# A change to a kernel

A Trainium2 kernel in Tile. Each change is traced through the code before it is run; then its result is given, and at the end why.

## The inputs

From the reference program:

~~~python
D_MODEL = 1024
BATCH = 1
SEQ = 1024
DEPTH = 1
DEC_BATCH = 1
DEC_SEQ = 512
PAST_LEN = 128
MIX_WIDTH = D_MODEL
MLA_HEADS = 8
QK_NOPE = 64
QK_ROPE = 32
V_HEAD = 64
MLA_WIDTH = MLA_HEADS * V_HEAD
Q_LORA = 256
KV_LORA = 256
FNET_GROUPS = 4
FNET_WIDTH = MIX_WIDTH - MLA_WIDTH
FNET_GROUP_DIM = FNET_WIDTH // FNET_GROUPS
IN_COLS = Q_LORA + KV_LORA + QK_ROPE + FNET_WIDTH
D_FF = 2816
CONV_W = 3
ROPE_THETA = 10000.0
RMS_EPS = 1e-6
Q_BLOCK = 128
ATTN_SCALE = 1.0 / math.sqrt(QK_NOPE + QK_ROPE)
kernel_name = "hybrid_mla_fnet_convffn_encoder"
_drawn_inputs = setup_inputs
def setup_inputs(seed: int = 0) -> dict:
    key = jax.random.key(seed)
    ks = jax.random.split(key, 20)
    f32 = jnp.float32
    def nrm(k, shape, fan_in):
        return jax.random.normal(k, shape, f32) * (fan_in ** -0.5)
    def gain(k, dim):
        return 1.0 + 0.02 * jax.random.normal(k, (DEPTH, dim), f32)
    return {
        "x_prompt": jax.random.normal(ks[0], (BATCH, SEQ, D_MODEL), f32),
        "x_sample": jax.random.normal(ks[1], (DEC_BATCH, DEC_SEQ, D_MODEL), f32),
        "g_pre_mix": gain(ks[2], D_MODEL),
        "w_in": nrm(ks[3], (DEPTH, D_MODEL, IN_COLS), D_MODEL),
        "g_q": gain(ks[4], Q_LORA),
        "w_uq": nrm(ks[5], (DEPTH, Q_LORA, MLA_HEADS * (QK_NOPE + QK_ROPE)), Q_LORA),
        "g_kv": gain(ks[6], KV_LORA),
        "w_ukv": nrm(ks[7], (DEPTH, KV_LORA, MLA_HEADS * (QK_NOPE + V_HEAD)), KV_LORA),
        "w_fnet": nrm(ks[8], (DEPTH, FNET_GROUPS, FNET_GROUP_DIM, FNET_GROUP_DIM), FNET_GROUP_DIM),
        "w_out": nrm(ks[9], (DEPTH, MIX_WIDTH, D_MODEL), MIX_WIDTH),
        "g_post_mix": gain(ks[10], D_MODEL),
        "g_pre_ffn": gain(ks[11], D_MODEL),
        "w_gate": nrm(ks[12], (DEPTH, D_MODEL, D_FF), D_MODEL),
        "w_up": nrm(ks[13], (DEPTH, D_MODEL, D_FF), D_MODEL),
        "conv_w": nrm(ks[14], (DEPTH, CONV_W, D_FF), CONV_W),
        "conv_b": 0.01 * jax.random.normal(ks[15], (DEPTH, D_FF), f32),
        "w_down": nrm(ks[16], (DEPTH, D_FF, D_MODEL), D_FF),
        "g_post_ffn": gain(ks[17], D_MODEL),
    }
def setup_inputs(seed=0):
    import zlib
    import numpy as np
    out = dict(_drawn_inputs(seed))
    spreads = {}
    factors = {'g_pre_mix': 3.33,
     'g_q': 8.0,
     'g_kv': 8.0,
     'g_post_mix': 3.536,
     'g_pre_ffn': 3.388,
     'conv_b': 22.834,
     'g_post_ffn': 17.762}
    for name, (base, spread) in spreads.items():
        noise = np.random.default_rng([zlib.crc32(name.encode()), seed]).standard_normal(out[name].shape)
        drawn = base * np.exp(spread * noise) if base else spread * noise
        out[name] = __import__('jax').numpy.asarray(drawn.astype(out[name].dtype))
    for name, factor in factors.items():
        out[name] = (out[name] * factor).astype(out[name].dtype)
    return out
~~~

## The kernel

This version passes the check below. Parts that the changes do not touch are left out, as marked.

~~~python
import math
from contextlib import ExitStack
import concourse.bass as bass
import concourse.tile as tile
from concourse import mybir
from concourse.masks import make_identity
from concourse._compat import with_exitstack
F32 = mybir.dt.float32
F32R = mybir.dt.float32r
AF = mybir.ActivationFunctionType
ALU = mybir.AluOpType
AX = mybir.AxisListType
PSUM = bass.MemoryType.PSUM
DRAM = bass.MemoryType.DRAM
P = 128
D = 1024
KT = D // P
S_LONG = 1024
S_SHORT = 512
HEADS = 8
NOPE = 64
ROPE = 32
LORA = 256
GROUPS = 4
D_FF = 2816
NJ = D_FF // P
EPS = 1e-6
ORDER = (7, 0, 1, 2, 3, 4, 5, 6)
ATTN_SCALE = 1.0 / math.sqrt(NOPE + ROPE)
NPG = 51
# ... lines 31 to 35 left out
def kernel_body(
    ctx: ExitStack,
    tc: tile.TileContext,
    x_prompt, x_sample, g_pre_mix, w_in, g_q, w_uq, g_kv, w_ukv, w_fnet, w_out,
    g_post_mix, g_pre_ffn, w_gate, w_up, conv_w, conv_b, w_down, g_post_ffn,
    t_rope, t_sel, t_dft, t_dft_l, t_dft_s,
    y_prompt, y_sample,
):
    nc = tc.nc
    w_in, w_uq, w_ukv, w_fnet, w_out = w_in[0], w_uq[0], w_ukv[0], w_fnet[0], w_out[0]
    w_gate, w_up, conv_w, w_down = w_gate[0], w_up[0], conv_w[0], w_down[0]
    sb = ctx.enter_context(tc.tile_pool(name="sb", bufs=1))
    psp = ctx.enter_context(tc.tile_pool(name="psp", bufs=1, space=PSUM))
    dr = ctx.enter_context(tc.tile_pool(name="dr", bufs=1, space=DRAM))
    uid = [0]
    def nm(base):
        uid[0] += 1
        return f"{base}_{uid[0]}"
    def pg(shape, dt, base):
        return sb.tile(shape, dt, tag="pg", bufs=NPG, name=nm(base))
    def small(base, n=1, bufs=8):
        return sb.tile([P, n], F32, tag=f"sm_{base}", bufs=bufs, name=nm(base))
    def ps1(base):
        return psp.tile([P, 512], F32, tag="ps", bufs=4, name=nm(base))
    def ps2(base):
        return psp.tile([P, 1024], F32, tag="ps2", bufs=2, name=nm(base))
    def f32(ap):
        return ap.bitcast(F32)
    mm = nc.tensor.matmul
    def load(dst, src):
        nc.sync.dma_start(dst, src)
    def store(dst, src):
        nc.sync.dma_start(dst, src)
    pending = [[], []]
    def store_later(dst, src):
        pending[1].append((dst, src))
    def flush(keep=0):
        pending[0] += pending[1][:0 if keep else len(pending[1])]
        for dst, src in pending[0]:
            store(dst, src)
        pending[:] = [pending[1] if keep else [], []]
    def split(hi, lo, src, lo_eng=None):
        nc.scalar.copy(hi, src)
        (lo_eng or nc.gpsimd).tensor_tensor(out=lo, in0=src, in1=f32(hi), op=ALU.subtract)
    ident = sb.tile([P, P], F32, name="ident")
    make_identity(nc, ident)
    sel = sb.tile([P, P], F32, name="sel")
    mhalf = sb.tile([P, 2], F32, name="mhalf")
    nc.vector.memset(mhalf, -0.5)
    mone = sb.tile([P, 1], F32, name="mone")
    nc.vector.memset(mone, -1.0)
    par = sb.tile([P, P], F32, name="par")
    first_row = {}
    def load_params(col, entries):
        rows = pg([P, P], F32, "parr")
        row = 0
        for keys, ap, n in entries:
            load(rows[row:row + n, :], ap.rearrange("(k p) -> k p", p=P))
            step = n // len(keys)
            for i, key in enumerate(keys):
                first_row[key] = col + row + i * step
            row += n
        return col, row, rows
    def finish_params(col, row, rows):
        pt0 = ps1("pt0")
        nc.tensor.transpose(pt0[:, 0:row], rows[0:row, :], ident[0:row, 0:row])
        nc.vector.tensor_copy(par[:, col:col + row], pt0[:, 0:row])
    def param(key, i):
        c = first_row[key] + i
        return par[:, c:c + 1]
    def rstd(ss, n, cols=1):
        v = small("v", cols)
        nc.vector.tensor_scalar(out=v, in0=ss, scalar1=1.0 / n, scalar2=EPS, op0=ALU.mult, op1=ALU.add)
        r = small("r", cols)
        nc.gpsimd.tensor_tensor(out=r, in0=v, in1=mhalf[:, 0:cols], op=ALU.pow)
        return r
    def transposed_split(blocks, col, gcol, base):
        pt = ps1(base)
        for b in range(4):
            nc.tensor.transpose(pt[:, b * P:(b + 1) * P], blocks[b][:, col:col + P], ident)
        t = pg([P, 2, 512], F32R, base)
        nc.scalar.activation(t[:, 0, :], pt, AF.Copy, scale=gcol)
        nc.vector.scalar_tensor_tensor(out=t[:, 1, :], in0=pt, scalar=gcol, in1=f32(t[:, 0, :]), op0=ALU.mult, op1=ALU.subtract)
        return t
    def seq(x, y, S, tdft, name):
# ... lines 121 to 124 left out
        q.mixT = dr.tile([D, S], F32, name=f"mixT_{name}")
        q.x1 = dr.tile([S, D], F32, name=f"x1_{name}")
# ... lines 127 to 132 left out
    def load_x(q, c, blocks=range(4)):
        xs = []
        for b in blocks:
            t0 = c * 512 + b * P
            xb = pg([P, D], F32, "xb")
            load(xb, q.x[t0:t0 + P, :])
            xs.append(xb)
        return xs
    def norm_x(xs):
        for xb in xs:
            junk = pg([P, D], F32, "junk")
            ss = small("ss")
            nc.scalar.activation(junk, xb, AF.Square, accum_out=ss)
            r = rstd(ss, D)
            nc.vector.tensor_scalar(out=xb, in0=xb, scalar1=r, scalar2=None, op0=ALU.mult)
    def prep_win(w, k, raw, eng):
        hi = pg([P, 1024], F32R, "winh")
        lo = pg([P, 1024], F32R, "winl")
        split(hi, lo, raw, eng)
        w.t.append((hi, lo))
    def load_win(k):
        raw = pg([P, 1024], F32, "winr")
        load(raw[:, 0:512], w_in[k * P:(k + 1) * P, 0:512])
        load(raw[:, 512:1024], w_in[k * P:(k + 1) * P, 544:1056])
        return raw
    def prep_win_kr(w):
        krr = pg([P, KT, 32], F32, "krr")
        load(krr, w_in[:, 512:544].rearrange("(k p) c -> p k c", p=P))
        w.kr = pg([P, KT, P], F32R, "krw")
        nc.scalar.copy(w.kr[:, :, 0:32], krr)
        nc.gpsimd.tensor_tensor(out=w.kr[:, :, 64:96], in0=krr, in1=f32(w.kr[:, :, 0:32]), op=ALU.subtract)
        for o in (0, 64):
            nc.gpsimd.tensor_copy(w.kr[:, :, o + 32:o + 48], f32(w.kr[:, :, o + 16:o + 32]))
            nc.gpsimd.tensor_copy(w.kr[:, :, o + 48:o + 64], f32(w.kr[:, :, o:o + 16]))
    def transpose_blocks(xs, k, bs, t):
        pt = ps1("hT")
        n = len(bs) * P
        for i, b in enumerate(bs):
            nc.tensor.transpose(pt[:, i * P:(i + 1) * P], xs[b][:, k * P:(k + 1) * P], ident)
        s, g = slice(bs[0] * P, bs[0] * P + n), param("pre", k)
        nc.scalar.activation(t[:, 0, s], pt[:, 0:n], AF.Copy, scale=g)
        nc.vector.scalar_tensor_tensor(out=t[:, 1, s], in0=pt[:, 0:n], scalar=g, in1=f32(t[:, 0, s]), op0=ALU.mult, op1=ALU.subtract)
    def transpose_x1(xs, k):
        return transposed_split(xs, k * P, param("pre", k), "hT")
    def in_products(w, hT, bs, outs, ks=range(KT)):
        for k in ks:
            wh, wl = w.t[k]
            for b, o in zip(bs, outs):
                s = slice(b * P, (b + 1) * P)
                for part, ww in ((0, wh), (0, wl), (1, wh)):
                    for i in range(2):
                        mm(o[i], hT[k][:, part, s], ww[:, i * 512:(i + 1) * 512],
                           start=(k == 0 and part == 0 and ww is wh), stop=(k == KT - 1 and part == 1))
    def pair_out(wide):
        if wide:
            t = ps2("pc")
            return t[:, 0:512], t[:, 512:1024]
        return ps1("pc"), ps1("pf")
    def in_finish(q, c, b, o, cb):
# ... lines 192 to 196 left out
        for i in range(2):
            hs = slice(i * LORA, (i + 1) * LORA)
            nc.scalar.activation(cn[:, hs], pc[:, hs], AF.Square, accum_out=ss[:, i:i + 1])
        r = rstd(ss, LORA, 2)
        for i in range(2):
            hs = slice(i * LORA, (i + 1) * LORA)
# ... lines 203 to 219 left out
    def key_rope(q, c, w, hT, cs4):
        pk = ps1("pk")
        for k in range(KT):
            mm(pk, w.kr[:, k, :], hT[k][:, 0, :], start=(k == 0), stop=False)
            mm(pk, w.kr[:, k, :], hT[k][:, 1, :], start=False, stop=(k == KT - 1))
        km = pg([P, 512], F32, "km")
        nc.vector.tensor_tensor(out=km, in0=pk, in1=cs4[:, c * 512:(c + 1) * 512], op=ALU.mult)
        return km
    def key_rope_finish(q, c, km):
        if q.kr is None:
            q.kr = pg([P, q.S], F32, "kr")
        pk2 = ps1("pk2")
        mm(pk2, sel, km, start=True, stop=True)
        nc.scalar.copy(q.kr[:, c * 512:(c + 1) * 512], pk2)
    def transpose_c(q, c, cb):
        for t in range(4):
            q.c[t][c] = transposed_split(cb, t * P, param("q", t) if t < 2 else param("kv", t - 2), "cT")
# ... lines 237 to 251 left out
    def fourier_load(q, n):
        raw = pg([P, 2, q.tdft.shape[3]], F32, "tr")
        load(raw, q.tdft[n])
        q.traw[n] = raw
    def fourier_table(q, n, eng=None):
        w = q.tdft.shape[3]
        if 4 * w <= 1024:
            t = pg([P, 2, 2, w], F32R, "th")
            th, tl = t[:, 0], t[:, 1]
        else:
            th = pg([P, 2, w], F32R, "th")
            tl = pg([P, 2, w], F32R, "tl")
        split(th, tl, q.traw[n], eng)
        q.tab[n] = (th, tl)
    def fourier_operand(q, key):
        eh = pg([P, 2, 512], F32R, "eh")
        el = pg([P, 2, 512], F32R, "el")
        split(eh, el, q.fold[key], nc.vector)
        q.ops[key] = (eh, el)
    def fourier_fold(q):
        a, b = q.fold["s", 0], q.fold["s", 1]
        for key, op in (("e", ALU.add), ("o", ALU.subtract)):
            t = q.fold[key] = pg([P, 2, 512], F32, "ff")
            nc.gpsimd.tensor_tensor(out=t, in0=a, in1=b, op=op)
    def fourier_positions(q, g):
        H, Q = q.S // 2, q.S // 4
        gs = slice(g * P, (g + 1) * P)
        yh = pg([P, 2, 2, Q], F32R, "yh")
        yl = pg([P, 2, 2, Q], F32R, "yl")
        py = [ps1("py"), ps1("py")]
        def products(i, cols, terms, first, last):
            o = py[i][:, cols]
            for z, (key, j, n, m, tc) in enumerate(terms):
                (eh, el), (th, tl) = q.ops[key], q.tab[n]
                a = first and z == 0
                mm(o, eh[:, j, gs], th[:, m, tc], start=a, stop=False)
                mm(o, eh[:, j, gs], tl[:, m, tc], start=False, stop=False)
                mm(o, el[:, j, gs], th[:, m, tc], start=False, stop=(last and z == len(terms) - 1))
        full = slice(0, H)
        if q.C == 1:
            for i, key in enumerate("sd"):
                products(i, full, [((key, 0), n, n, i, full) for n in range(2)], True, True)
        else:
            products(1, full, [(("d", 0), n, 0, n, full) for n in range(2)], True, False)
            for c, key in enumerate("eo"):
                cs = slice(c * Q, (c + 1) * Q)
                products(0, cs, [(key, n, 2, n, cs) for n in range(2)], True, True)
            products(1, full, [(("d", 1), n, 1, n, full) for n in range(2)], False, True)
        for i in range(2):
            src, dh, dl = py[i][:, full], yh[:, :, i, :], yl[:, :, i, :]
            if q.C == 2 and i == 0:
                src = src.rearrange("p (c t j) -> p c t j", c=2, t=2)
                dh, dl = (t.rearrange("p t (j c) -> p c t j", c=2) for t in (dh, dl))
            else:
                src = src.rearrange("p (t j) -> p t j", t=2)
            nc.scalar.copy(dh, src)
            nc.vector.tensor_tensor(out=dl, in0=src, in1=f32(dh), op=ALU.subtract)
        return yh, yl
    def fourier_channels(q, g, w, y):
        S, H, Q = q.S, q.S // 2, q.S // 4
        norm = 1.0 / math.sqrt(S * P)
        gs = slice(g * P, (g + 1) * P)
        yh, yl = y
        yh2, yl2 = (t.rearrange("p t i j -> p t (i j)") for t in y)
        def product(o, i, yhi, ylo):
            mm(o, w.hi[:, i, gs], yhi, start=True, stop=False)
            mm(o, w.hi[:, i, gs], ylo, start=False, stop=False)
            mm(o, w.lo[:, i, gs], yhi, start=False, stop=True)
        pv = ps1("pv")
        product(pv[:, 0:H], 1, yh2[:, 1, :], yl2[:, 1, :])
        pu = ps1("pu")
        product(pu[:, 0:H], 0, yh2[:, 0, :], yl2[:, 0, :])
        px = ps1("px")
        product(px[:, 0:2], 0, yh2[:, 1, 0:2], yl2[:, 1, 0:2])
        vs = pg([P, H], F32, "vs")
        nc.scalar.mul(vs, pv[:, 0:H], norm)
        nc.vector.memset(vs[:, 0:1], 0.0)
        fT = pg([P, S], F32, "fT")
        def stt(o, a, b, op):
            nc.vector.scalar_tensor_tensor(out=o, in0=a, scalar=norm, in1=b, op0=ALU.mult, op1=op)
        stt(fT[:, 0:H:2], pu[:, 0:Q], vs[:, 0:Q], ALU.subtract)
        stt(fT[:, 1:H:2], pu[:, Q:H], vs[:, Q:H], ALU.subtract)
        stt(fT[:, S - 2:H:-2], pu[:, 1:Q], vs[:, 1:Q], ALU.add)
        stt(fT[:, S - 1:H:-2], pu[:, Q:H], vs[:, Q:H], ALU.add)
        nc.scalar.mul(fT[:, H:H + 1], px[:, 0:1], norm)
        store(q.mixT[512 + g * P:512 + (g + 1) * P, :], fT)
    def fourier_steps(q, w):
        y = [None] * GROUPS
        def positions(g):
            y[g] = fourier_positions(q, g)
        def channels(g):
            fourier_channels(q, g, w, y[g])
        steps = [lambda: positions(0)]
        for g in range(GROUPS):
            if g + 1 < GROUPS:
                steps.append(lambda g=g: positions(g + 1))
            steps.append(lambda g=g: channels(g))
        return steps
    def load_attention(ws, w, cols):
        for kt in range(2):
            raw = pg([P, HEADS, cols], F32, "wqkvr")
            load(raw, w[kt * P:(kt + 1) * P, :].rearrange("p (h c) -> p h c", h=HEADS))
            ws.append(raw)
    def prep_attention_kv(w, wkv):
        w.q, w.k, w.v = [], [], []
        for kt in range(2):
            raw = wkv[kt]
            t = pg([P, 2, HEADS, 64], F32R, "wv")
            split(t[:, 0], t[:, 1], raw[:, :, 64:128], nc.vector)
            w.v.append(t.rearrange("p t h c -> p t (h c)"))
            t = pg([P, 2, HEADS, 64], F32R, "wk")
            for d0, s0, n in ((0, ORDER[0], 1), (1, 0, HEADS - 1)):
                split(t[:, 0, d0:d0 + n], t[:, 1, d0:d0 + n], raw[:, s0:s0 + n, 0:64])
            w.k.append(t.rearrange("p t h c -> p t (h c)"))
    def prep_attention_q(w, wq):
        for kt in range(2):
            raw = wq[kt]
            arr = pg([P, HEADS, P], F32, "wqa")
            for odd in range(2):
                src = raw[:, odd::2, :]
                dst = arr[:, odd::2, :]
                n0, r0 = (0, 64) if odd else (64, 0)
                nc.vector.tensor_copy(dst[:, :, n0:n0 + 64], src[:, :, 0:64])
                nc.vector.tensor_copy(dst[:, :, r0:r0 + 32], src[:, :, 64:96])
                nc.vector.tensor_copy(dst[:, :, r0 + 32:r0 + 48], src[:, :, 80:96])
                nc.vector.tensor_copy(dst[:, :, r0 + 48:r0 + 64], src[:, :, 64:80])
            hi = pg([P, HEADS, P], F32R, "wqh")
            lo = pg([P, HEADS, P], F32R, "wql")
            split(hi, lo, arr)
            w.q.append((hi, lo))
        w.cs = []
        for i in range(2):
            t = pg([P, S_LONG], F32, "cs")
            load(t, t_rope[i])
            w.cs.append(t)
    def attention_values(q, w, blocks=None):
        for b in blocks or range(q.KB):
            c, s = b // 4, slice((b % 4) * P, (b % 4 + 1) * P)
            pv = ps1("pv")
            for kt in range(2):
                ct = q.c[2 + kt][c]
                mm(pv, ct[:, 0, s], w.v[kt][:, 0, :], start=(kt == 0), stop=False)
                mm(pv, ct[:, 0, s], w.v[kt][:, 1, :], start=False, stop=False)
                mm(pv, ct[:, 1, s], w.v[kt][:, 0, :], start=False, stop=(kt == 1))
            t = pg([P, 4, 4, 64], F32R, "vc")
            src = pv.rearrange("p (a b c) -> p a b c", a=4, b=2)
            nc.scalar.copy(t[:, :, 0:4:3, :], src)
            nc.vector.tensor_tensor(out=t[:, :, 1:3, :], in0=src, in1=f32(t[:, :, 0:4:3, :]), op=ALU.subtract)
            q.vc[b] = t.rearrange("p a b c -> p a (b c)")
    def attention_keys(q):
        S, C = q.S, q.C
        for odd in range(2):
            rows = slice(64, P) if odd else slice(0, 64)
            if C == 1:
                t = pg([P, 2, S], F32R, "kt")
                hi, lo = t[:, 0, :], t[:, 1, :]
            else:
                hi, lo = pg([P, S], F32R, "kt"), pg([P, S], F32R, "kt")
            nc.scalar.copy(hi[rows, :], q.kr[rows, :])
            nc.vector.tensor_tensor(out=lo[rows, :], in0=q.kr[rows, :], in1=f32(hi[rows, :]), op=ALU.subtract)
            q.ks.append((hi, lo))
    def project_k(q, w, i):
        for c in range(q.C):
            pk = ps1("pk")
            s0 = i * P
            for kt in range(2):
                ct = q.c[2 + kt][c]
                mm(pk, w.k[kt][:, 0, s0:s0 + P], ct[:, 0, :], start=(kt == 0), stop=False)
                mm(pk, w.k[kt][:, 0, s0:s0 + P], ct[:, 1, :], start=False, stop=False)
                mm(pk, w.k[kt][:, 1, s0:s0 + P], ct[:, 0, :], start=False, stop=(kt == 1))
            cc = slice(c * 512, (c + 1) * 512)
            for odd in (1, 0):
                rows = slice(0, 64) if odd else slice(64, P)
                hi, lo = q.ks[odd]
                nc.scalar.copy(hi[rows, cc], pk[rows, :])
                nc.vector.tensor_tensor(out=lo[rows, cc], in0=pk[rows, :], in1=f32(hi[rows, cc]), op=ALU.subtract)
    def project_q(q, w, h):
        S = q.S
        if q.C == 1:
            t = pg([P, 2, S], F32R, "qh")
            hi, lo = t[:, 0, :], t[:, 1, :]
        else:
            hi, lo = pg([P, S], F32R, "qh"), pg([P, S], F32R, "ql")
        for c in range(q.C):
            pq = ps1("pq")
            for kt in range(2):
                ct = q.c[kt][c]
                wh, wl = w.q[kt]
                mm(pq, wh[:, h, :], ct[:, 0, :], start=(kt == 0), stop=False)
                mm(pq, wh[:, h, :], ct[:, 1, :], start=False, stop=False)
                mm(pq, wl[:, h, :], ct[:, 0, :], start=False, stop=(kt == 1))
            cc = slice(c * 512, (c + 1) * 512)
            t = pg([P, 512], F32, "qt")
            nc.vector.tensor_tensor(out=t, in0=pq, in1=w.cs[h % 2][:, cc], op=ALU.mult)
            split(hi[:, cc], lo[:, cc], t, nc.vector if q.C == 1 else None)
        q.qt[h] = (hi, lo)
    def scores(q, h, c, b, pr):
        S = q.S
        qh, ql = q.qt[h]
        kh, kl = q.ks[h % 2]
        s = slice(c * 512 + b * P, c * 512 + (b + 1) * P)
        sc = ps2("sc")
        halves = [slice(i * 512, (i + 1) * 512) for i in range(q.C)]
        for st, mv, a, z in ((qh, kh, True, False), (qh, kl, False, False), (ql, kh, False, True)):
            for hs in halves:
                mm(sc[:, hs], st[:, s], mv[:, hs], start=a, stop=z)
        mx = small("mx")
        sm = small("sm")
        nc.vector.tensor_reduce(out=mx, in_=sc[:, 0:S], op=ALU.max, axis=AX.X, negate=True)
        nc.scalar.activation(pr, sc[:, 0:S], AF.Exp, bias=mx, scale=1.0, accum_out=sm)
        rs = small("rs")
        nc.gpsimd.tensor_tensor(out=rs, in0=sm, in1=mone, op=ALU.pow)
        nc.gpsimd.tensor_tensor(out=pr, in0=pr, in1=rs.to_broadcast([P, S]), op=ALU.mult)
    def transpose_p(q, prs, kb):
        pt = ps1("pt")
        for b in range(4):
            nc.tensor.transpose(pt[:, b * P:(b + 1) * P], prs[b][:, kb * P:(kb + 1) * P], ident)
        t = pg([P, 2, 512], F32R, "pT")
        nc.scalar.copy(t[:, 0, :], pt)
        nc.vector.tensor_tensor(out=t[:, 1, :], in0=pt, in1=f32(t[:, 0, :]), op=ALU.subtract)
        return t
    def values(q, h, kb, t, pa):
        st = q.vc[kb][:, h // 2, (h % 2) * P:(h % 2 + 1) * P]
        mm(pa, st, t[:, 0, :], start=(kb == 0), stop=False)
        mm(pa, st, t[:, 1, :], start=False, stop=(kb == q.KB - 1))
    def attention_finish(q, h, c, pa):
        rows, other = (slice(64, P), slice(0, 64)) if h % 2 else (slice(0, 64), slice(64, P))
        t = pg([P, 512], F32, "at")
        nc.scalar.copy(t[rows, :], pa[other, :])
        nc.vector.tensor_tensor(out=t[rows, :], in0=pa[rows, :], in1=t[rows, :], op=ALU.add)
        store(q.mixT[h * 64:(h + 1) * 64, c * 512:(c + 1) * 512], t[rows, :])
    def attention(seqs, w, late, hooks):
        units = [(q, h, c) for q in seqs for h in ORDER for c in range(q.C)]
        LAG = 4
        queue = []
        prev = None
        def weigh():
            q, h, c, kb, t, pa = queue.pop(0)
            values(q, h, kb, t, pa)
            if kb == q.KB - 1:
                attention_finish(q, h, c, pa)
        for i in range(len(units) + 1):
            cur = units[i] if i < len(units) else None
            if cur is None:
                while queue:
                    weigh()
                rest = late()
# ... lines 499 to 501 left out
            for b in range(4):
                if cur is not None:
# ... lines 504 to 513 left out
                    prs.append(pr)
                    if after is not None and after[2] == 0:
                        if b == 0:
                            project_q(after[0], w, after[1])
                        if b == 3 and after[1] % 2 == 1 and after[1] != ORDER[0]:
                            project_k(after[0], w, (after[1] + 1) // 2)
                        if b == 3 and after[1] == ORDER[0]:
                            attention_keys(after[0])
                            project_k(after[0], w, 0)
                if prev is not None:
                    q, h, c, ps = prev
                    per = q.KB // 4
                    for kb in range(b * per, (b + 1) * per):
# ... lines 527 to 530 left out
                        if len(queue) > LAG:
                            weigh()
                if cur is None and b == 0:
                    rest()
            prev = (*cur, prs) if cur is not None else None
        while queue:
            weigh()
    def load_wout(k):
        raw = pg([P, D], F32, "wor")
        load(raw, w_out[k * P:(k + 1) * P, :])
        return raw
    def prep_wout(raw, eng=None):
        hi = pg([P, D], F32R, "woh")
        lo = pg([P, D], F32R, "wol")
        split(hi, lo, raw, eng)
        return hi, lo
    def broadcast_gain(g):
        t = pg([P, D], F32, "gb")
        load(t, g.to_broadcast([P, D]))
        return t
    def mix_load(q, c):
        raws = []
        for k in range(0, KT, 2):
            raw = pg([P, 2, 512], F32, "mtr")
            load(raw, q.mixT[k * P:(k + 2) * P, c * 512:(c + 1) * 512].rearrange("(k p) s -> p k s", p=P))
            raws.append(raw)
        return raws
    def mix_operands(raws):
        mt = []
        for k, raw in enumerate(raws):
            hi = pg([P, 2, 512], F32R, "mth")
            lo = pg([P, 2, 512], F32R, "mtl")
            split(hi, lo, raw, nc.vector if k % 2 else nc.gpsimd)
            mt += [(hi[:, 0], lo[:, 0]), (hi[:, 1], lo[:, 1])]
        return mt
    HALVES = (slice(0, 512), slice(512, 1024))
    def out_product(b, mt, w):
        s = slice(b * P, (b + 1) * P)
        pm = ps2("pm")
        for k in range(KT):
            ah, al = mt[k]
            wh, wl = w[k]
            for st, mv in ((ah, wh), (ah, wl), (al, wh)):
                for hs in HALVES:
                    mm(pm[:, hs], st[:, s], mv[:, hs], start=(k == 0 and st is ah and mv is wh), stop=(k == KT - 1 and st is al))
        return pm
    def out_finish(q, c, b, pm, gb):
# ... lines 578 to 582 left out
        nc.scalar.activation(m, pm, AF.Square, accum_out=ss)
        r = rstd(ss, D)
        nc.vector.scalar_tensor_tensor(out=m, in0=pm, scalar=r, in1=gb, op0=ALU.mult, op1=ALU.mult)
        nc.vector.tensor_tensor(out=xb, in0=xb, in1=m, op=ALU.add)
        store(q.x1[t0:t0 + P, :], xb)
        ss = small("ss")
        nc.scalar.activation(m, xb, AF.Square, accum_out=ss)
        r = rstd(ss, D)
        nc.vector.tensor_scalar(out=m, in0=xb, scalar1=r, scalar2=None, op0=ALU.mult)
        return m
    def out_block(q, c, b, mt, w, gb):
        return out_finish(q, c, b, out_product(b, mt, w), gb)
    def transpose_h2(q, c, hb):
        for k in range(KT):
            q.h2[k][c] = transposed_split(hb, k * P, param("ffn", k), "h2T")
    def tt(eng, o, a, b, op):
        eng.tensor_tensor(out=o, in0=a, in1=b, op=op)
    def combine_left(a11, a12, a21, a22, base, eng):
        s12, s34 = pg([P, 2, 512], F32, base), pg([P, 2, 512], F32, base)
        n = a11.shape[1]
        s = [t[:, i, 0:n] for t in (s12, s34) for i in range(2)]
        tt(eng, s[0], a21, a22, ALU.add)
        tt(eng, s[1], s[0], a11, ALU.subtract)
        tt(eng, s[2], a11, a21, ALU.subtract)
        tt(eng, s[3], a12, s[1], ALU.subtract)
        return s12, s34
    def combine_right(b11, b12, b21, b22, base, eng, eng2=None):
        t12, t34 = pg([P, 2, 512], F32, base), pg([P, 2, 512], F32, base)
        tt(eng, t12[:, 0, :], b12, b11, ALU.subtract)
        tt(eng, t12[:, 1, :], b22, t12[:, 0, :], ALU.subtract)
        tt(eng2 or eng, t34[:, 0, :], b22, b12, ALU.subtract)
        tt(eng2 or eng, t34[:, 1, :], b21, t12[:, 1, :], ALU.subtract)
        return t12, t34
    def operand(src, base, eng):
        t = pg([P, 2, 512], F32R, base)
        split(t[:, 0, :], t[:, 1, :], src, eng)
        return t
    NPAIR = NJ // 2
    A11, A12, A22, S1, S2, S3, S4 = range(7)
    left = [dr.tile([7, P, 768], F32, name=f"left_{p}") for p in range(NPAIR)]
    def load_weight(w, j):
        raw = pg([P, KT, P], F32, "wr")
        load(raw, w[:, j * P:(j + 1) * P].rearrange("(k p) c -> p k c", p=P))
        return raw
    def convolve(g, t, j, S):
        nc.scalar.activation(t, g, AF.Identity, scale=param("w1", j), bias=param("cb", j))
        nc.vector.scalar_tensor_tensor(out=t[:, 1:S], in0=g[:, 0:S - 1], scalar=param("w0", j), in1=t[:, 1:S], op0=ALU.mult, op1=ALU.add)
        nc.vector.scalar_tensor_tensor(out=t[:, 0:S - 1], in0=g[:, 1:S], scalar=param("w2", j), in1=t[:, 0:S - 1], op0=ALU.mult, op1=ALU.add)
        nc.scalar.activation(t, t, AF.Gelu_apprx_tanh)
    class ShortGateUp:
        AHEAD = 3
        def __init__(self, q):
            self.q = q
            self.order = [(kind, j) for j in range(NJ) for kind in "gu"]
            self.done = 0
            self.ready = {}
            self.pair = None
        def prepare(self, upto):
            while self.done < min(upto, len(self.order)):
                kind, j = key = self.order[self.done]
                raw = load_weight(w_gate if kind == "g" else w_up, j)
                hi = pg([P, KT, P], F32R, "wh")
                lo = pg([P, KT, P], F32R, "wl")
                split(hi, lo, raw, nc.vector if kind == "u" else nc.gpsimd)
                self.ready[key] = (hi, lo)
                self.done += 1
        def product(self, kind, j, o):
            self.prepare(self.order.index((kind, j)) + 1 + self.AHEAD)
            hi, lo = self.ready.pop((kind, j))
            for k in range(KT):
                for st, part in ((hi, 0), (hi, 1), (lo, 0)):
                    mm(o, st[:, k, :], self.q.h2[k][0][:, part, :], start=(k == 0 and st is hi and part == 0), stop=(k == KT - 1 and st is lo))
            return o
        def unit(self, j):
            S = self.q.S
# ... lines 658 to 665 left out
            if j % 2:
                p, H, ta = j // 2, S // 2, self.pair
                s = combine_left(ta[:, 0, 0:H], ta[:, 1, 0:H], ta[:, 0, H:S], ta[:, 1, H:S], "sa", nc.vector)
                o = left[p].rearrange("i p c -> p i c")[:, :, 512:768]
                store_later(o[:, A11:A12 + 1, :], ta[:, :, 0:H])
# ... lines 671 to 673 left out
    class LongGateUp:
        def __init__(self, q):
            self.q = q
            self.a = [[None] * 4 for _ in range(7)]
            self.raw, self.w = {}, {}
            self.t = None
# ... lines 680 to 696 left out
        def left_operands(self, kk, n):
            for i, src in self.parts[n]:
                self.a[i][kk] = operand(src, "hl", nc.vector if i % 2 else nc.gpsimd)
        def fetch(self, j):
            if j < NJ and j not in self.raw:
                self.raw[j] = load_weight(w_gate, j), load_weight(w_up, j)
        def weight_steps(self, j):
# ... lines 704 to 710 left out
            def step(n):
                if n == "b11":
                    box["t"] = combine_right(b11, b12, b21, b22, "wt", nc.gpsimd)
                t12, t34 = box["t"]
                src = dict(b11=b11, t2=t12[:, 1, :], b21=b21, t1=t12[:, 0, :], t3=t34[:, 0, :], t4=t34[:, 1, :], b22=b22)[n]
                w[n] = operand(src, "wx", nc.vector if n in ("t1", "b22") else nc.gpsimd)
            return [lambda n=n: step(n) for n in ("b11", "t2", "b21", "t1", "t3", "t4", "b22")]
        def product(self, o, i, w, start, stop):
            for kk in range(4):
                a, s = self.a[i][kk], slice(kk * P, (kk + 1) * P)
                for wp, ap in ((0, 0), (0, 1), (1, 0)):
                    mm(o, w[:, wp, s], a[:, ap, :], start=(start and kk == 0 and wp == 0 and ap == 0), stop=(stop and kk == 3 and wp == 1), skip_group_check=True)
        def unit(self, j, down=None):
            S = self.q.S
# ... lines 725 to 770 left out
            p, t1, t2 = j // 2, self.t, t
            s = combine_left(t1[:, 0:512], t2[:, 0:512], t1[:, 512:S], t2[:, 512:S], "sa", nc.vector)
            if down is not None:
                down.raw["aw", 0, p] = s[0][:, 0:1, :]
# ... lines 775 to 780 left out
    class Down:
        AHEAD = 9
        BLOCKS = (4, 5, 0, 1, 2, 3)
        ORDER = (
            (S1, "t1", True), (S2, "t2", True), (A22, "t4", True), (A11, (0, 0), True), (A12, (1, 0), False), (S3, "t3", True), (S4, (1, 1), True),
        )
        def __init__(self, short, long):
            self.rows = [(long, b * P, 512 + b * P) for b in range(4)] + [(short, b * P, 256 + b * P) for b in range(2)]
            self.keys = [(n, p) for n in range(7) for p in range(NPAIR)]
            self.done = self.fetched = 0
            self.raw, self.ready, self.comb = {}, {}, {}
        def fetch(self, upto):
            while self.fetched < min(upto, len(self.keys)):
                n, p = key = self.keys[self.fetched]
                i, what, _ = self.ORDER[n]
                if p % 2 == 0 and ("aw", n, p) not in self.raw:
                    self.raw["aw", n, p] = self.left(i, range(p, min(p + 2, NPAIR)), slice(0, 512), "raw")
                if p % 4 == 0:
# ... lines 799 to 812 left out
        def left(self, i, ps, cols, base):
            ra = pg([P, len(ps), cols.stop - cols.start], F32, base)
            for z, p in enumerate(ps):
                load(ra[:, z, :], left[p][i, :, cols])
            return ra
        def both(self, ra, base):
            hi, lo = (pg(list(ra.shape), F32R, base) for _ in range(2))
            split(hi, lo, ra, nc.vector)
            return hi, lo
        def right(self, n, p, what):
# ... lines 823 to 825 left out
            if what == "t3":
                tt(nc.vector, rb[:, 1, :], rb[:, 1, :], rb[:, 0, :], ALU.subtract)
                return rb[:, 1, :]
            if what == "t1" and p % 2 == 0:
                self.comb[p // 2] = pg([P, 2, 512], F32, "tc")
            t = self.comb[p // 2][:, p % 2, :]
            if what == "t1":
                tt(nc.vector, t, rb[:, 1, :], rb[:, 0, :], ALU.subtract)
            else:
                tt(nc.vector, t, rb, t, ALU.subtract)
            return t
        def prepare(self, upto):
            self.fetch(upto)
            while self.done < min(upto, len(self.keys)):
                n, p = self.keys[self.done]
                if p % 2 == 0:
                    self.wide = self.both(self.raw.pop(("aw", n, p)), "aw")
                if p % 4 == 0:
                    self.narrow = self.both(self.raw.pop(("an", n, p)), "an")
                w = operand(self.right(n, p, self.ORDER[n][1]), "bw", nc.gpsimd)
                self.ready[n, p] = ([t[:, p % 2, :] for t in self.wide], [t[:, p % 4, :] for t in self.narrow], w)
                self.done += 1
        def products(self, o, b, ops, start, stop):
            wide, narrow, w = ops
            (ah, al), s = (wide, b) if b < 4 else (narrow, b - 4)
            s = slice(s * P, (s + 1) * P)
            for st, wp in ((ah, 0), (ah, 1), (al, 0)):
                mm(o, st[:, s], w[:, wp, :], start=(start and st is ah and wp == 0), stop=(stop and st is al), skip_group_check=True)
        def banks(self):
            wide = ps2("po2")
            return [ps1("po") for _ in range(4)] + [wide[:, 0:512], wide[:, 512:1024]]
        def halves(self, base):
            t = [pg([P, 2, 512], F32, base) for _ in range(3)]
            return [t[b // 2][:, b % 2, :] for b in range(6)]
        def run(self):
            self.junk = pg([P, D], F32, "junk")
            last = 6
            blocks = self.BLOCKS
            for n in range(last):
                if self.ORDER[n][2]:
                    bk = self.banks()
                for p in range(NPAIR):
                    at = n * NPAIR + p
                    self.fetch(at + 3 + self.AHEAD)
                    self.prepare(at + 1 + min(self.AHEAD, 6 + 2 * at))
                    ops = self.ready.pop((n, p))
                    for b in range(6):
                        self.products(bk[b], b, ops, self.ORDER[n][2] and p == 0, p == NPAIR - 1)
                    flush()
                    if n == 5 and p % 2 == 0:
                        self.start_first(c11[p // 2], ss[p // 2])
                if n == 0:
                    m5 = self.halves("m5")
                    for b in range(6):
                        nc.scalar.copy(m5[b], bk[b])
                elif n == 1:
                    u1 = self.halves("u1")
                    for b in range(6):
                        nc.scalar.copy(u1[b], bk[b])
                elif n == 2:
                    m4 = self.halves("m4")
                    for b in range(6):
                        nc.scalar.copy(m4[b], bk[b])
                elif n == 3:
                    for b in range(6):
                        tt(nc.vector, u1[b], bk[b], u1[b], ALU.add)
                    for b in range(6):
                        for m in (m4, m5):
                            tt(nc.gpsimd, m[b], u1[b], m[b], ALU.add)
                elif n == 4:
                    self.gb = broadcast_gain(g_post_ffn)
                    c11, ss = self.halves("c11"), [small("ssd", 2) for _ in range(6)]
                    for b in range(6):
                        nc.scalar.copy(c11[b], bk[b])
                elif n == 5:
                    c2 = {}
                    for b in blocks:
                        c2[b] = pg([P, 2, 512], F32, "c2")
                        for i, m in enumerate((m4, m5)):
                            tt(nc.vector, c2[b][:, i, :], bk[b], m[b], ALU.add)
            self.prepare(len(self.keys))
            bk = self.banks()
            flush()
            xb = self.residual(blocks[0], 1)
            for i, b in enumerate(blocks):
                nxt = self.residual(blocks[i + 1], 1) if i < 5 else None
                for p in range(NPAIR):
                    self.products(bk[b], b, self.ready[last, p], p == 0, p == NPAIR - 1)
                    if i < 3 and p in (2, 7):
                        k = blocks[2 * i + p // 7]
                        self.finish_second(k, c2[k])
                self.finish_first(b, bk[b], m5[b], c11[b], ss[b], xb)
                xb = nxt
        def residual(self, b, i):
            q, t0 = self.rows[b][0], self.rows[b][i]
            xb = pg([P, D], F32, "x1")
            load(xb, q.x1[t0:t0 + P, :])
            return xb
        def finish_second(self, b, c):
            q, _, t0 = self.rows[b]
            c = c.rearrange("p i c -> p (i c)")
            xb = self.residual(b, 2)
            ss = small("ss")
            nc.scalar.activation(self.junk, c, AF.Square, accum_out=ss)
            tt(nc.gpsimd, c, c, self.gb, ALU.mult)
            r = rstd(ss, D)
            nc.vector.scalar_tensor_tensor(out=xb, in0=c, scalar=r, in1=xb, op0=ALU.mult, op1=ALU.add)
            store(q.y[t0:t0 + P, :], xb)
        def start_first(self, c, ss):
            nc.scalar.activation(self.junk[:, 0:512], c, AF.Square, accum_out=ss[:, 0:1])
            tt(nc.gpsimd, c, c, self.gb[:, 0:512], ALU.mult)
        def finish_first(self, b, po, u, c11, ss, xb):
            q, t0, _ = self.rows[b]
            c = pg([P, 512], F32, "c12")
            tt(nc.vector, c, po, u, ALU.add)
            nc.scalar.activation(self.junk[:, 0:512], c, AF.Square, accum_out=ss[:, 1:2])
            sa = small("ss")
            tt(nc.vector, sa, ss[:, 0:1], ss[:, 1:2], ALU.add)
            tt(nc.vector if b in self.BLOCKS[-2:] else nc.gpsimd, c, c, self.gb[:, 512:1024], ALU.mult)
            r = rstd(sa, D)
            for h, hs in ((c11, HALVES[0]), (c, HALVES[1])):
                nc.vector.scalar_tensor_tensor(out=xb[:, hs], in0=h, scalar=r, in1=xb[:, hs], op0=ALU.mult, op1=ALU.add)
                store(q.y[t0:t0 + P, hs], xb[:, hs])
    short = seq(x_sample, y_sample, S_SHORT, t_dft_s, "s")
    long = seq(x_prompt, y_prompt, S_LONG, t_dft_l, "l")
    chunks = [(short, 0), (long, 0), (long, 1)]
    win = Ctx()
    win.t = []
    xs, raws = [], []
    for b in range(4):
        xs += load_x(*chunks[0], (b,))
        if b == 0:
            pre = load_params(0, [(("pre",), g_pre_mix[0], KT)])
        raws.append(load_win(b))
    raws += [load_win(k) for k in range(4, KT)]
    hT = [pg([P, 2, 512], F32R, "hT") for _ in range(KT)]
    first = [pair_out(True), pair_out(True)]
    norm_x(xs[0:1])
    finish_params(*pre)
    prep_win(win, 0, raws[0], nc.vector)
    transpose_blocks(xs, 0, (0,), hT[0])
    norm_x(xs[1:2])
    in_products(win, hT, (0,), first[0:1], (0,))
    prep_win(win, 1, raws[1], nc.vector)
    transpose_blocks(xs, 1, (0,), hT[1])
    in_products(win, hT, (0,), first[0:1], (1,))
    prep_win(win, 2, raws[2], nc.gpsimd)
    for k in range(2):
        transpose_blocks(xs, k, (1,), hT[k])
        in_products(win, hT, (1,), first[1:2], (k,))
    for k in range(2, KT):
        transpose_blocks(xs, k, (0, 1), hT[k])
        if k + 1 < KT:
            prep_win(win, k + 1, raws[k + 1], nc.gpsimd if k % 2 else nc.vector)
        in_products(win, hT, (0, 1), first, (k,))
        if k in (2, 3):
            norm_x(xs[k:k + 1])
        if k >= 4:
            for i in (2 * k - 8, 2 * k - 7):
                transpose_blocks(xs, i, (2, 3), hT[i])
    prep_win_kr(win)
    load(sel, t_sel)
    rest = load_params(KT, [
        (("ffn",), g_pre_ffn[0], KT), (("q",), g_q[0], 2), (("kv",), g_kv[0], 2),
        (("w0", "w1", "w2"), conv_w.rearrange("i f -> (i f)"), 3 * NJ), (("cb",), conv_b[0], NJ),
    ])
    cs4 = pg([P, S_LONG], F32, "cs4")
    load(cs4, t_rope[2])
    prev = None
    fs = []
    def between0():
        wf.append(prep_fourier())
        for n in range(2):
            fourier_load(short, n)
            fourier_table(short, n, nc.vector if n % 2 else nc.gpsimd)
        for key in "sd":
            fourier_operand(short, (key, 0))
        fs.extend(fourier_steps(short, wf[0]))
    def between1():
        load_attention(wkvr, w_ukv, NOPE + 64)
        for f in fs[:3]:
            f()
    def between2():
        for f in fs[3:7]:
            f()
        for n in (0, 2):
            fourier_load(long, n)
    def between3():
        prep_attention_kv(wa, wkvr)
        fourier_fold(long)
        fs[7]()
        fourier_table(long, 0)
    wf, wkvr, wqr = [], [], []
    wa = Ctx()
    between = [between0, between1, between2, between3]
    for i, (q, c) in enumerate(chunks):
        if i + 1 < len(chunks):
            xs = load_x(*chunks[i + 1])
        cb = Blocks()
        blocks = [0, 1, 2, 3]
        if i == 0:
            for b, o in enumerate(first):
                in_finish(q, c, b, o, cb)
            blocks = [2, 3]
        for b in blocks:
            o = pair_out(not (i == 0 and b == 2))
            in_products(win, hT, (b,), (o,))
            if b == 3 and i + 1 < len(chunks):
                nxt = [transpose_x1(xs, k) for k in range(2)]
            in_finish(q, c, b, o, cb)
            if b == 0 and i == 1:
                finish_params(*rest)
            if b == 0 and prev is not None:
                key_rope_finish(prev[0], prev[1], prev[3])
                transpose_c(*prev[:3])
            if b == 2 and i + 1 < len(chunks):
                norm_x(xs)
            if i == 2:
                between[b]()
        cur = hT
        if i + 1 < len(chunks):
            hT = nxt + [transpose_x1(xs, k) for k in range(2, KT)]
        else:
            transpose_c(q, c, cb)
        km = key_rope(q, c, win, cur, cs4)
        prev = (q, c, cb, km)
    fourier_load(long, 1)
    load_attention(wqr, w_uq, NOPE + ROPE)
    fourier_operand(long, ("d", 0))
    fourier_table(long, 2)
    for key in "eo":
        fourier_operand(long, key)
    attention_values(short, wa)
    key_rope_finish(prev[0], prev[1], prev[3])
    fourier_table(long, 1)
    fourier_operand(long, ("d", 1))
    for i, f in enumerate(fourier_steps(long, wf[0])):
        f()
        if i == 1:
            prep_attention_q(wa, wqr)
            attention_keys(short)
    project_k(short, wa, 0)
    project_q(short, wa, ORDER[0])
    gb1 = broadcast_gain(g_post_mix)
    wo = []
    hooks = {}
    def at(unit, f):
        hooks.setdefault(unit, []).append(f)
    box = {}
    raws = {}
    def wload(k):
        raws[k] = load_wout(k)
    def wsplit(k):
        wo.append(prep_wout(raws[k], nc.vector if k % 2 else nc.gpsimd))
    for k, load_at, split_at in (
        (0, (5, 0, 0), (5, 1, 2)), (1, (5, 1, 0), (6, 0, 2)), (2, (6, 1, 2), (7, 0, 0)), (3, (6, 1, 2), (7, 0, 1)),
        (4, (6, 1, 3), (7, 0, 2)), (5, (7, 0, 0), (7, 0, 3)), (6, (7, 0, 1), (7, 1, 0)), (7, (7, 0, 2), (7, 1, 1)),
    ):
        at(("l", *load_at), lambda k=k: wload(k))
        at(("l", *split_at), lambda k=k: wsplit(k))
    for b in range(8):
        at(("s", b // 2, 0, b % 2 * 2), lambda b=b: attention_values(long, wa, (b,)))
    at(("l", 7, 1, 0), lambda: box.update(mr=mix_load(short, 0), mt=[]))
    at(("l", 7, 1, 3), lambda: box["mt"].extend(mix_operands(box["mr"][0:2])))
    gu_short, gu_long = ShortGateUp(short), LongGateUp(long)
    def mix_short():
        mt = box["mt"]
        mt += mix_operands(box["mr"][2:4])
        hb = box["hb"] = []
        for b in range(3):
            hb.append(out_block(short, 0, b, mt, wo, gb1))
            if b == 1:
                gu_short.prepare(2)
        return lambda: hb.append(out_block(short, 0, 3, mt, wo, gb1))
    attention((short, long), wa, mix_short, hooks)
    short.h2 = [[None] for _ in range(KT)]
    transpose_h2(short, 0, box["hb"])
    hb = ([], [])
    steps = {}
    steps[1] = [lambda: box.update(mr=mix_load(long, 0))]
    steps[2] = [lambda: box.update(mt=mix_operands(box["mr"]))]
    def blocks(c, bs):
        for b in bs:
            hb[c].append(out_block(long, c, b, box["mt"], wo, gb1))
    def last_block():
        raws = mix_load(long, 1)
        pm = out_product(3, box["mt"], wo)
        box["mt"] = mix_operands(raws)
        hb[0].append(out_finish(long, 0, 3, pm, gb1))
    steps[3] = [lambda: blocks(0, range(2))]
    steps[4] = [lambda: blocks(0, (2,)), last_block]
    steps[5] = [lambda: blocks(1, range(2))]
    steps[6] = [lambda: blocks(1, range(2, 4))]
    for kk in range(4):
        steps[8 + 3 * kk] = [lambda kk=kk: gu_long.left(kk, hb)]
        steps[9 + 3 * kk] = [lambda kk=kk: gu_long.left_operands(kk, slice(0, 4))]
        steps[10 + 3 * kk] = [lambda kk=kk: gu_long.left_operands(kk, slice(4, 7))]
    steps.setdefault(NJ - 2, []).append(lambda: gu_long.fetch(0))
    steps.setdefault(NJ - 1, []).extend([lambda: [f() for f in gu_long.weight_steps(0)], lambda: gu_long.fetch(1)])
    for j in range(NJ):
        for f in steps.get(j, ()):
            f()
        gu_short.unit(j)
    down = Down(short, long)
    for j in range(NJ):
        gu_long.unit(j, down if j == NJ - 1 else None)
    down.run()
def _tables():
    import numpy as np
    f4 = np.float32
    pos = np.arange(S_LONG, dtype=f4)
    inv = (f4(10000.0) ** (-np.arange(0, ROPE, 2, dtype=f4) / f4(ROPE))).astype(f4)
    ang = (pos[:, None] * inv[None, :]).astype(f4)
    cos, sin = np.cos(ang).T.astype(f4), np.sin(ang).T.astype(f4)
    one = np.ones((64, S_LONG), f4)
    rot = np.concatenate([cos, cos, -sin, sin])
    rope = np.stack([
        np.concatenate([rot, one]) * f4(ATTN_SCALE),
        np.concatenate([one, rot]) * f4(ATTN_SCALE),
        np.concatenate([rot, rot]),
    ]).astype(f4)
    r = np.arange(P)
    sel = (r[:, None] % 32 == r[None, :] % 32).astype(f4)
    a = 2 * np.pi * ((r[:, None] * r[None, :]) % P) / P
    dft = np.stack([np.cos(a), np.sin(a)]).astype(f4)
    out = [np.ascontiguousarray(rope), sel, dft]
    for S in (S_LONG, S_SHORT):
        H, Q = S // 2, S // 4
        n, j = np.arange(H), np.arange(Q)
        ae = 2 * np.pi * ((n[:, None] * j[None, :]) % H) / H
        ao = 2 * np.pi * ((n[:, None] * (2 * j + 1)[None, :]) % S) / S
        se = np.sin(ae)
        se[:, 0] = np.where(n % 2, -1.0, 1.0)
        odd = np.concatenate([np.cos(ao), np.sin(ao)], 1).reshape(H // P, P, H)
        if S == S_SHORT:
            even = np.concatenate([np.cos(ae), se], 1).reshape(H // P, P, H)
            t = np.stack([even, odd], 2)
        else:
            even = np.concatenate([np.cos(ae[:, 0::2]), se[:, 0::2], np.cos(ae[:, 1::2]), se[:, 1::2]], 1)[:Q].reshape(Q // P, P, H)
            t = np.concatenate([odd, even]).reshape(3, 2, P, H).transpose(0, 2, 1, 3)
        out.append(np.ascontiguousarray(t).astype(f4))
    return out
_INS = ['x_prompt', 'x_sample', 'g_pre_mix', 'w_in', 'g_q', 'w_uq', 'g_kv', 'w_ukv', 'w_fnet', 'w_out',
        'g_post_mix', 'g_pre_ffn', 'w_gate', 'w_up', 'conv_w', 'conv_b', 'w_down', 'g_post_ffn']
_TABLES = ['t_rope', 't_sel', 't_dft', 't_dft_l', 't_dft_s']
_OUTS = [((1, S_LONG, D), 'float32'), ((1, S_SHORT, D), 'float32')]
def kernel(**inputs):
    import numpy as _np
    import concourse.bacc as _bacc
    import concourse.tile as _tile
    from concourse import mybir as _mybir
    from concourse.bass_utils import run_bass_kernel_spmd as _run
    nc = _bacc.Bacc("TRN2", target_bir_lowering=False, num_devices=1)
    arrays, args = {}, []
    feeds = [(n, _np.ascontiguousarray(inputs[n])) for n in _INS] + list(zip(_TABLES, _tables()))
    for name, a in feeds:
        arrays[f"in_{name}_dram"] = a
        args.append(nc.dram_tensor(f"in_{name}_dram", a.shape, _mybir.dt.from_np(a.dtype), kind="ExternalInput").ap())
    for i, (shape, dtype) in enumerate(_OUTS):
        dt = _mybir.dt.from_np(_np.dtype(dtype))
        args.append(nc.dram_tensor(f"out_{i}_dram", shape, dt, kind="ExternalOutput").ap())
# ... lines 1187 to 1191 left out
~~~

## The check

Each version is built for the chip and then run in the instruction-level simulator with its race detector on. The run must end, and the outputs must be finite and agree with the reference within bounds. A version can fail by a data race, a semaphore race, a deadlock, NaN or inf, wrong values, a read of memory that it has not written, or a refusal by the build. The simulator fills memory that was never written with NaN and refuses most reads of bytes that still belong to an earlier tile. Tile gives a tile its slot at its first write; tiles of one tag take their slots in the order in which the code first writes them, while other ready work may be reordered; a deadlock over slots is found when the kernel is built.

## Change 1, to the kernel above

~~~diff
--- before.py
+++ after.py
@@ -941,8 +941,8 @@
             nc.scalar.activation(self.junk[:, 0:512], c, AF.Square, accum_out=ss[:, 1:2])
             sa = small("ss")
             tt(nc.vector, sa, ss[:, 0:1], ss[:, 1:2], ALU.add)
+            r = rstd(sa, D)
             tt(nc.vector if b in self.BLOCKS[-2:] else nc.gpsimd, c, c, self.gb[:, 512:1024], ALU.mult)
-            r = rstd(sa, D)
             for h, hs in ((c11, HALVES[0]), (c, HALVES[1])):
                 nc.vector.scalar_tensor_tensor(out=xb[:, hs], in0=h, scalar=r, in1=xb[:, hs], op0=ALU.mult, op1=ALU.add)
                 store(q.y[t0:t0 + P, hs], xb[:, hs])
@@ -1002,7 +1002,6 @@
             fourier_operand(short, (key, 0))
         fs.extend(fourier_steps(short, wf[0]))
     def between1():
-        load_attention(wkvr, w_ukv, NOPE + 64)
         for f in fs[:3]:
             f()
     def between2():
@@ -1011,10 +1010,8 @@
         for n in (0, 2):
             fourier_load(long, n)
     def between3():
-        prep_attention_kv(wa, wkvr)
         fourier_fold(long)
         fs[7]()
-        fourier_table(long, 0)
     wf, wkvr, wqr = [], [], []
     wa = Ctx()
     between = [between0, between1, between2, between3]
@@ -1040,6 +1037,10 @@
                 transpose_c(*prev[:3])
             if b == 2 and i + 1 < len(chunks):
                 norm_x(xs)
+            if i == 1 and b == 0:
+                load_attention(wkvr, w_ukv, NOPE + 64)
+            if i == 1 and b == 1:
+                prep_attention_kv(wa, wkvr)
             if i == 2:
                 between[b]()
         cur = hT
@@ -1051,6 +1052,7 @@
         prev = (q, c, cb, km)
     fourier_load(long, 1)
     load_attention(wqr, w_uq, NOPE + ROPE)
+    fourier_table(long, 0)
     fourier_operand(long, ("d", 0))
     fourier_table(long, 2)
     for key in "eo":
~~~

### Trace

1. The hunks, in order.
 - `finish_first`: `r = rstd(sa, D)` now precedes the gain multiply of `c`. Tags `sm_v`, `sm_r`.
 - `between1`: loses `load_attention(wkvr, ...)`, two `pg` raws.
 - `between3`: loses `prep_attention_kv` (four `pg` tiles) and `fourier_table(long, 0)` (two).
 - Chunk loop: at i=1, b=0 the w_ukv load; at i=1, b=1 its preparation.
 - After the loop: `fourier_table(long, 0)` before `fourier_operand(long, ("d", 0))`.

2. `rstd` reads `sa`, written by the preceding Vector add, and the constant `mhalf`. The multiply reads `c` and `self.gb`. Neither reads the other's output. `v` and `r` keep their place in their own tags, and `r` is still made before both final uses. The arithmetic is unchanged.

3. Are `wkvr` and `wa` bound when read at i=1? `wf, wkvr, wqr = [], [], []` and `wa = Ctx()` stand before the loop. The raws are [128, 8, 128] fp32, 4 KiB each. b=0 appends two, and b=1 indexes `wkv[0]`, `wkv[1]`. No gain is folded into them, so `finish_params(*rest)` need not come first. Each condition holds once, so nothing is appended twice.

4. Does `fourier_table(long, 0)` still find its source? `between2` runs `for n in (0, 2)` and sets `q.traw[0]`. The new call is after that and before `fourier_steps(long, ...)`, whose products read `q.tab[0]`. w=512 gives separate `th` and `tl`, both fully written by `split`. The raw lives longer, but the last chunk's products and key rope have by then released the input weights and hT.

5. Slots: `NPG = 51`, 4 KiB each. Four tiles (`wv` ×2, `wk` ×2) now live from i=1, b=1. Count the end of i=1, at the transposes k=2..7:
 - input weights 16, `krw` 1, `cs4` 1: 18;
 - current hT 8, next hT 8, xs 4: 38;
 - short.c 4, short.kr 1: 43;
 - short folds 2, long chunk-0 data 2: 47;
 - cb 2 if `Blocks` packs two 512-wide blocks per slot: 49;
 - new attention tiles 4: 53.
 The old figure is 49. The fold storage and `Blocks` are left out, so this part is an estimate.

6. Does 53 against 51 close a cycle? Next hT k=6 and k=7 would wait for a slot, each holding one `ps` tile. `ps` has four. `key_rope` needs one, `pk`, third in line, and its matmuls read only `w.kr` and the current hT. They can run ahead, and they are the last readers of those eight tiles. Eight slots return and k=6, k=7 proceed. `km` follows in tag order. With cb at four tiles the shortage would be four, and all `ps` slots would be held.

7. i=2, b=0, `between0`. Fixed: 18 + hT 8 + c 8 + kr 2 = 36. Long folds and chunk-0 data 4, cb 1, attention 4 make 45. wf 2 (`prep_fourier` left out) and two short tables give 49, short folds 2 give 51. Operand "s" needs `eh`, `el`: 53, two over. What can release a slot?

8. The b=2 product takes the `ps2` slot freed by `in_finish` of b=0. The b=3 product needs the slot of b=1. If b=1 writes the second halves of tiles opened at b=0, it needs no new `pg` slot, so `in_finish` of b=1 can run, the b=3 product follows, and all 16 input-weight tiles are released. If b=1 opens a tile of its own, the tag order puts it behind the stuck `el`, which is a cycle. `in_finish` is partly left out.

9. Which form is it? cb is built as `Blocks()`, while lists of full 4 KiB blocks (`hb`) are plain lists. Blocks here are 512 wide, and `fourier_operand` splits folds holding two blocks per tile. That supports packing. The i=2 `between1` also supports early release: without it, y0, y1, `vs` and `fT` would exceed 51 in the passing code.

10. Later steps of i=2: `between1` needs two fewer raws and `between3` six fewer tiles than before. The input weights are gone by then under step 8, so these places are lighter.

11. Legality: the prep splits use `nc.scalar.copy` and Vector or GpSimd on SBUF only, and no PSUM operand reaches GpSimd. Tile generates the waits for moved instructions, and the mixT stores are untouched.

12. No value, initialisation or race fault follows. The riskiest new access is the `wv`/`wk` allocation one chunk early, against 51 slots. It is closed by `key_rope` running on the fourth-deep `ps` tag and by the `ps2` products running ahead, provided `Blocks` packs pairs. The forecast is a pass, with a slot deadlock as the remaining risk.

Verdict before the run: it passes the check (chance of passing: 62 in 100).

### Result

The version passed the check. It also gave the right result on a Trainium2 chip.

## Why change 1 passed

A near version deadlocked:

~~~text
DeadlockException: Deadlock detected!
Tile hT_207_1059 (needed by I-1060, InstActivation from kernel.py::117) is waiting for a slot of tag 'pg' of pool 'sb' (bufs=51); all of that tag's slots are held by cT_151_750, cT_153_758, cT_155_766, cT_157_774, cn_142_726, cn_171_909, cs4_78_398, fd_98_491, fs_97_490, hT_117_580, hT_119_588, hT_124_607, hT_126_615, hT_128_623, hT_130_631, hT_132_639, hT_134_647, hT_200_1033, hT_202_1041, kr_148_741, krw_76_384, winh_29_144, winh_36_166, winh_39_180, winh_44_209, winh_51_238, winh_58_267, winh_63_298, winh_68_329, winl_30_145, winl_37_167, winl_40_181, winl_45_210, winl_52_239, winl_59_268,  [cut]
[cut]
~~~

From that version to this one:

~~~diff
--- before.py
+++ after.py
@@ -381,5 +381,4 @@
             w.q.append((hi, lo))
         w.cs = []
-    def load_rope(w):
         for i in range(2):
             t = pg([P, S_LONG], F32, "cs")
@@ -943,6 +942,6 @@
             sa = small("ss")
             tt(nc.vector, sa, ss[:, 0:1], ss[:, 1:2], ALU.add)
+            r = rstd(sa, D)
             tt(nc.vector if b in self.BLOCKS[-2:] else nc.gpsimd, c, c, self.gb[:, 512:1024], ALU.mult)
-            r = rstd(sa, D)
             for h, hs in ((c11, HALVES[0]), (c, HALVES[1])):
                 nc.vector.scalar_tensor_tensor(out=xb[:, hs], in0=h, scalar=r, in1=xb[:, hs], op0=ALU.mult, op1=ALU.add)
@@ -1014,5 +1013,4 @@
         fourier_fold(long)
         fs[7]()
-        fourier_table(long, 0)
     wf, wkvr, wqr = [], [], []
     wa = Ctx()
@@ -1044,8 +1042,4 @@
             if i == 1 and b == 1:
                 prep_attention_kv(wa, wkvr)
-            if i == 1 and b == 1:
-                load_attention(wqr, w_uq, NOPE + ROPE)
-            if i == 1 and b == 2:
-                prep_attention_q(wa, wqr)
             if i == 2:
                 between[b]()
@@ -1058,4 +1052,6 @@
         prev = (q, c, cb, km)
     fourier_load(long, 1)
+    load_attention(wqr, w_uq, NOPE + ROPE)
+    fourier_table(long, 0)
     fourier_operand(long, ("d", 0))
     fourier_table(long, 2)
@@ -1069,5 +1065,5 @@
         f()
         if i == 1:
-            load_rope(wa)
+            prep_attention_q(wa, wqr)
             attention_keys(short)
     project_k(short, wa, 0)
~~~

The tight place is the end of the second trip (`i == 1`), where the rest of the next `hT` is allotted. The near version's message lists, before its cut, 4 `cT`, 2 `cn`, `cs4`, `fd`, `fs`, 8 current and 2 next `hT`, `kr`, `krw` and 8 `winh`. With 8 `winl` that is 37. The 14 others are likely 4 `xb`, 4 `wk`/`wv`, 4 `wqh`/`wql` and 2 not identified.

`hT_207`, likely k=2, finds no slot. Transposes k=2 to 5 then hold all four `ps` tiles. `pk = ps1("pk")` in `key_rope`, whose matmuls read the current `hT` last, comes after all six transposes in the order of the `ps` tag, so it never starts. The eight slots never return.

In this version `prep_attention_q(wa, wqr)` stays after the loop, so its four kept tiles are absent and 47 slots are held there. k=2 to 5 fit, and k=6 and 7 wait with one `ps` tile each. `pk` gets the third, its matmuls run, and eight slots come back. The 53 tiles wanted against `NPG = 51` thus close no cycle. The deciding rule is the code's slot counts plus tag-order allotment at first write, confirmed by the message.

The trace in hindsight. Step 6 decided it: a shortage of two leaves `pk` a `ps` tile. The near version wants 53 + 4 = 57, a shortage of six.

Steps 5, 7, 8 and 9 rested on left-out lines (`in_finish`, `prep_fourier`, the fold storage). The message supports packing at that point: only `cn_142` and `cn_171` are held, and four such tiles would not suit a passing run. Its 51 held slots, with only two of the next `hT` among them, fit 57 there and so 53 here. The pass settles that `between0` does not deadlock. The exact 53 of step 7, and step 9's claim that the passing code would exceed 51, are not run as counts. The chip result agrees with steps 2 and 12 on values.

To carry over. When preparation of long-lived tiles moves earlier into a loop short of slots, count the shortage at the tightest trip and compare it with the slots of the second tag that the waiting instructions hold. The reader that frees the first tag must still get one.
